# A change to a kernel

A Trainium2 kernel in Tile for eight cores. Each change is traced through the code before it is run; then its result is given, and at the end why.

## The inputs

From the reference program:

~~~python
D_MODEL = 1024
BATCH = 1
SEQ = 512
DEPTH = 1
HEAD_DIM = 64
N_HEADS_A = 8
N_HEADS_B = 8
WIDTH_A = N_HEADS_A * HEAD_DIM
WIDTH_B = N_HEADS_B * HEAD_DIM
ROPE_DIM = HEAD_DIM // 4
ROPE_THETA = 500000.0
IDX_HEADS = 8
IDX_DIM = 64
TOPK_MAX = 256
BLOCK_Q = 128
D_FF = 4 * D_MODEL
EPS = 1e-6
IN_SPLITS = (WIDTH_A, WIDTH_A, WIDTH_A,
             WIDTH_B, WIDTH_B, WIDTH_B,
             IDX_HEADS * IDX_DIM, IDX_DIM,
             IDX_HEADS,
             D_MODEL, D_MODEL)
IN_COLS = sum(IN_SPLITS)
kernel_name = "hybrid_dsa_stickbreaking_sqrelu_block"
_drawn_inputs = setup_float32
def setup_float32(seed: int = 0) -> dict:
    key = jax.random.key(0)
    ks = jax.random.split(key, 16)
    f32 = jnp.float32
    nrm = lambda k, shape, fan_in: jax.random.normal(k, shape, f32) * (fan_in ** -0.5)
    gain = lambda k: 1.0 + 0.05 * jax.random.normal(k, (DEPTH, D_MODEL), f32)
    return {
        "x": jax.random.normal(ks[0], (BATCH, SEQ, D_MODEL), f32),
        "c": jax.random.normal(ks[1], (BATCH, D_MODEL), f32),
        "w_ada": nrm(ks[2], (DEPTH, D_MODEL, 6 * D_MODEL), D_MODEL),
        "b_ada": 0.01 * jax.random.normal(ks[3], (DEPTH, 6 * D_MODEL), f32),
        "g_pre_mix": gain(ks[4]),
        "w_in": nrm(ks[5], (DEPTH, D_MODEL, IN_COLS), D_MODEL),
        "w_up_a": nrm(ks[6], (DEPTH, WIDTH_A, D_MODEL), WIDTH_A),
        "w_up_b": nrm(ks[7], (DEPTH, WIDTH_B, D_MODEL), WIDTH_B),
        "w_out": nrm(ks[8], (DEPTH, D_MODEL, D_MODEL), D_MODEL),
        "g_post_mix": gain(ks[9]),
        "g_pre_ffn": gain(ks[10]),
        "w_ff1": nrm(ks[11], (DEPTH, D_MODEL, D_FF), D_MODEL),
        "w_ff2": nrm(ks[12], (DEPTH, D_FF, D_MODEL), D_FF),
        "g_post_ffn": gain(ks[13]),
    }
def setup_float32(seed=0):
    import zlib
    import numpy as np
    out = dict(_drawn_inputs(seed))
    spreads = {}
    factors = {'b_ada': 2.92}
    for name, (base, spread) in spreads.items():
        noise = np.random.default_rng([zlib.crc32(name.encode()), seed]).standard_normal(out[name].shape)
        drawn = base * np.exp(spread * noise) if base else spread * noise
        out[name] = __import__('jax').numpy.asarray(drawn.astype(out[name].dtype))
    for name, factor in factors.items():
        out[name] = (out[name] * factor).astype(out[name].dtype)
    return out
def setup_inputs():
    return {k: jnp.asarray(v).astype(jnp.bfloat16) for k, v in setup_float32(0).items()}
~~~

## The kernel

This version passes the check below. Parts that the changes do not touch are left out, as marked.

~~~python
import numpy as np
import ml_dtypes
import concourse.bass as bass
import concourse.tile as tile
from concourse import mybir
AF = mybir.ActivationFunctionType
OP = mybir.AluOpType
AX = mybir.AxisListType
BF = mybir.dt.bfloat16
F32 = mybir.dt.float32
RG = [list(range(8))]
EPS = 1e-6
NEG = -1e30
bf16 = ml_dtypes.bfloat16
def input_shard_spec():
    R = ("core_a", "core_b", "hbm")
    return {
        "c": (None, R),
        "w_ada": (None, R, None),
        "w_ff1": (None, None, R),
        "w_ff2": (None, R, None),
    }
def _tables():
    half = 8
    inv = 500000.0 ** (-np.arange(0, 16, 2, dtype=np.float64) / 16)
    ang = np.arange(512, dtype=np.float64)[:, None] * inv[None, :]
    cos, sin = np.cos(ang), np.sin(ang)
    cs = np.zeros((128, 512))
    cs[0:64] = 1.0
    cs[0:8] = cos.T
    cs[8:16] = cos.T
    cs[64:72] = -sin.T
    cs[72:80] = sin.T
    k = np.arange(512)
    cm = np.where(k[None, :] <= k[:, None], 0.0, NEG)
    p = np.arange(128)
    d0 = ((p[:, None] < 64) & (p[:, None] == p[None, :] % 64)).astype(np.float64)
    d1 = ((p[:, None] >= 64) & (p[:, None] - 64 == p[None, :] % 64)).astype(np.float64)
    ntri = -(p[:, None] >= p[None, :]).astype(np.float64)
    nones = -np.ones((128, 128))
    bones = (p[:, None] // 64 == p[None, :] // 64).astype(np.float64)
    strict = np.where(p[None, :] > p[:, None], 0.0, NEG)
    pack = np.concatenate([np.eye(128), d0 + d1, d0, d1, ntri, nones, strict, bones], axis=1)
    c2 = np.zeros((2, 64, 512))
    c2[0] = 1.0
    c2[0, 0:8] = cos.T
    c2[0, 8:16] = cos.T
    c2[1, 0:8] = sin.T
    c2[1, 8:16] = -sin.T
    rot = np.concatenate([0.125 * c2, c2], axis=1).transpose(1, 0, 2).reshape(128, 1024)
    perm = np.zeros((128, 128))
    for b in (0, 64):
        for d in range(8):
            perm[b + d, b + d + 8] = 1.0
            perm[b + d + 8, b + d] = 1.0
    pack = np.concatenate([pack, perm], axis=1)
    return rot.astype(bf16), cs[0:80].astype(bf16), cm.astype(bf16), pack.astype(bf16), (p[:, None] % 32 == p[None, :] % 32).astype(np.float32)
def kernel(tc, ins, outs):
    nc = tc.nc
    out = outs[0][0]
    rot_np, cs_np, cm_np, pack_np, dsum_np = _tables()
    rot_d = nc.inline_tensor(rot_np, name="tbl_rot")
    cs_d = nc.inline_tensor(cs_np, name="tbl_cs")
    cm_d = nc.inline_tensor(cm_np, name="tbl_cm")
    pack_d = nc.inline_tensor(pack_np, name="tbl_pack")
    dsum_d = nc.inline_tensor(dsum_np, name="tbl_dsum")
    x_d = ins["x"][0]
    win_d = ins["w_in"][0]
    ET = mybir.EngineType
    chain = []
    def dep(a, b, why):
        tc.add_manual_dep(
            a.ins, b.ins.name,
            mybir.DependencyInfo(mybir.DependencyClass.Sync, mybir.DependencyReason.DATA),
            reason=why,
        )
    def load(dst, src, after=None):
        i = nc.sync.dma_start(out=dst, in_=src)
        if after is not None:
            dep(i, after, "pace")
        if len(chain) >= 2:
            dep(i, chain[-2], "pace")
        chain.append(i)
        return i
    def coll(o, i, kind, pat):
        sem = cc.sems[len(used)]
        used.append(sem)
        n = cc.remote_dma_broadcast_einops(o, i, remote_sem=sem, **{kind: pat})
        cc.wait_inc(sem, n, acquire=[o])
    def kslices(src):
        return src.rearrange("(k p) c -> p k c", p=128)
    with tc.sbuf_pool(name="sb", bufs=1) as sb:
        cur_pool = [sb]
        def T(shape, dt, name, **kw):
            return cur_pool[0].tile(shape, dt, name=name, **kw)
        def M(shape, dt, name, **kw):
            return sb.tile(shape, dt, name=name, **kw)
# ... lines 98 to 100 left out
        pmg = sb.tile([128, 8, 16], F32, name="pmg")
        kkg = sb.tile([64, 8, 512], BF, name="kkg")
        qg = sb.tile([64, 8, 64], BF, name="qg")
        vag = sb.tile([128, 8, 4, 64], BF, name="vag")
        obg = sb.tile([64, 8, 64], BF, name="obg")
        gg = sb.tile([128, 8, 2, 64], BF, name="gg")
        pmbg = sb.tile([128, 8, 32], F32, name="pmbg")
        used = []
        cc_cm = tc.collective(replica_groups=RG, sems=7, shared_outs=[t[:] for t in (pmg, qg, kkg, vag, obg, gg, pmbg)])
        cc = cc_cm.__enter__()
        pid = nc.sync.partition_id()
        r64 = pid * 64
        pidv = nc.vector.partition_id()
        craw = M([128, 1], BF, "craw")
        nc.scalar.dma_start(out=craw[:], in_=ins["c"][0].rearrange("(p o) -> p o", o=1))
        xt = [sb1.tile([128, 1024], BF, name=f"xt{i}") for i in range(4)]
        wadaA = sb1.tile([128, 2048], BF, name="wadaA")
        pack = M([128, 9, 128], BF, "pack")
        nc.sync.dma_start(out=xt[0][:], in_=x_d[0:128, :])
        nc.scalar.dma_start(out=pack[:, 0:2, :], in_=pack_d[:, 0:256].rearrange("p (a c) -> p a c", a=2))
        nc.sync.dma_start(out=wadaA[:], in_=ins["w_ada"][0][:, 0:2048])
        for i in range(1, 4):
            nc.sync.dma_start(out=xt[i][:], in_=x_d[128 * i:128 * i + 128, :])
        ident, dd, d0, d1, ntri, nones, strict, bones, perm = (pack[:, i, :] for i in range(9))
        vecr = [M([64, 128], BF, f"vecr{i}") for i in range(2)]
        for v in vecr:
            nc.vector.memset(v[:], 0.0)
        b_ada = ins["b_ada"][0].rearrange("(a c) -> a c", c=128)
        nc.scalar.dma_start(out=vecr[0][0:48, :], in_=b_ada)
        for t, o_, nm in ((0, 48, "g_pre_mix"), (1, 0, "g_post_mix"), (1, 8, "g_pre_ffn"), (1, 16, "g_post_ffn")):
            (nc.gpsimd if t else nc.scalar).dma_start(out=vecr[t][o_:o_ + 8, :], in_=ins[nm][0].rearrange("(a c) -> a c", c=128))
        wq = M([128, 8, 584], BF, "wq")
        def load_wq(i, after=None):
            return load(wq[:, 2 * i:2 * i + 2, :], kslices(win_d[256 * i:256 * i + 256, 3072:3656]), after)
        load_wq(0)
        cs = M([80, 512], BF, "cs")
        nc.sync.dma_start(out=cs[:], in_=cs_d[:, :])
        cm = M([128, 256], BF, "cm")
        csown = M([80, 64], BF, "csown")
        dsum = M([128, 128], F32, "dsum")
        eps = M([128, 1], F32, "eps")
        warm = M([128, 512], BF, "warm")
        nc.gpsimd.memset(warm[:], 0.0)
        nc.vector.memset(eps[:], EPS)
        wki = M([128, 8, 80], BF, "wki")
        wka = M([128, 8, 128], BF, "wka")
        rot = M([128, 2, 512], BF, "rot")
        wsi = M([128, 8, 11, 16], BF, "wsi")
        nc.gpsimd.memset(wsi[:, :, 8:11, :], 0.0)
        hT = M([128, 8, 512], BF, "hT")
        hTo = M([128, 8, 64], BF, "hTo")
        vecs = M([128, 88], F32, "vecs")
        modA = M([128, 16], F32, "modA")
        s1 = M([128, 8], F32, "s1")
        silu = M([128, 1], BF, "silu")
        with tc.psum_pool(name="p1", bufs=1) as p1, tc.manual_schedule(engines={ET.PE, ET.Activation, ET.DVE}):
            pwarm = p1.tile([128, 512], F32, name="pwarm")
            def dummy(n):
                for _ in range(n):
                    nc.tensor.matmul(pwarm[:], warm[:, 0:128], warm[:], start=True, stop=True)
            ss = M([128, 4], F32, "ss")
            nc.vector.memset(ss[:], 1.0)
            cden = M([128, 1], F32, "cden")
            nc.scalar.activation(cden[:], craw[:], AF.Exp, scale=-1.0)
            nc.vector.tensor_scalar(cden[:], cden[:], 1.0, None, op0=OP.add)
            nc.vector.reciprocal(cden[:], cden[:])
            nc.vector.tensor_tensor(silu[:], craw[:], cden[:], op=OP.mult)
            rstd = M([128, 4], F32, "rstd")
            junk = sb1.tile([128, 1024], BF, name="junk")
            junk2 = sb1.tile([128, 1024], BF, name="junk2")
            xn = [sb1.tile([128, 1024], BF, name=f"xn{i}") for i in range(4)]
            tpb = [[p1.tile([128, 4, 256], BF, name=f"tpb{h}{q}") for q in range(2)] for h in range(2)]
            pmod = p1.tile([128, 16], F32, name="pmod")
            pvec = p1.tile([128, 128], BF, name="pvec")
            pm = M([128, 16], F32, "pm")
            def sumsq(i):
                if i != 2:
                    nc.scalar.activation(junk[:], xt[i][:], AF.Square, accum_out=ss[:, i:i + 1])
                else:
                    nc.vector.scalar_tensor_tensor(junk2[:], xt[i][:], 1.0, xt[i][:], op0=OP.mult, op1=OP.mult, accum_out=ss[:, i:i + 1])
            def norm(i):
                nc.scalar.activation(rstd[:, i:i + 1], ss[:, i:i + 1], AF.Ln, scale=1.0 / 1024, bias=eps[:])
                nc.scalar.activation(rstd[:, i:i + 1], rstd[:, i:i + 1], AF.Exp, scale=-0.5)
                nc.vector.tensor_scalar(xn[i][:], xt[i][:], rstd[:, i:i + 1], None, op0=OP.mult)
            def xpose(i):
                for d in range(8):
                    nc.tensor.transpose(tpb[i // 2][d // 4][:, d % 4, 128 * (i % 2):128 * (i % 2) + 128], xn[i][:, 128 * d:128 * d + 128], ident)
            def vecT(t):
                nc.tensor.transpose(pvec[:, 64 * t:64 * t + 64], vecr[t][:], ident[0:64, 0:64])
            def evac(h):
                r = slice(256 * h, 256 * h + 256)
                for d in range(4):
                    nc.scalar.activation(hT[:, d, r], tpb[h][0][:, d, :], AF.Identity, scale=s1[:, d:d + 1], bias=modA[:, d:d + 1])
                for d in range(4, 8):
                    nc.vector.tensor_scalar(hT[:, d, r], tpb[h][1][:, d - 4, :], s1[:, d:d + 1], modA[:, d:d + 1], op0=OP.mult, op1=OP.add)
            dummy(7)
            sumsq(0)
            norm(0)
            for m in range(16):
                nc.tensor.matmul(pmod[:, m:m + 1], wadaA[:, 128 * m:128 * m + 128], silu[:], start=True, stop=True)
            nc.vector.tensor_copy(pm[:], pmod[:])
            coll(pmg[:], pm[:], "repeat", "R p f -> S p R f")
            xpose(0)
            vecT(0)
            sumsq(1)
            sumsq(2)
            norm(1)
            xpose(1)
            sumsq(3)
            nc.vector.tensor_copy(vecs[:, 0:64], pvec[:, 0:64])
            red = nc.vector.tensor_reduce(modA[:], pmg[:].rearrange("p r f -> p f r"), axis=AX.X, op=OP.add)
            nc.vector.tensor_tensor(modA[:], modA[:], vecs[:, 0:16], op=OP.add)
            nc.vector.scalar_tensor_tensor(s1[:], modA[:, 8:16], 1.0, vecs[:, 48:56], op0=OP.add, op1=OP.mult)
            norm(2)
            norm(3)
            xpose(2)
            xpose(3)
            vecT(1)
            evac(0)
            evac(1)
            dummy(3)
            nc.vector.tensor_copy(csown[:], cs[:, bass.ds(pidv * 64, 64)])
            nc.vector.tensor_copy(vecs[:, 64:88], pvec[:, 64:88])
            nc.vector.tensor_copy(hTo[:, 0:4, :], hT[:, 0:4, bass.ds(pidv * 64, 64)])
            nc.vector.tensor_copy(hTo[:, 4:8, :], hT[:, 4:8, bass.ds(pidv * 64, 64)])
        sb1_cm.__exit__(None, None, None)
        load_wq(1)
        load_wq(2)
        load_wq(3)
        nc.sync.dma_start(out=pack[:, 2:9, :], in_=pack_d[:, 256:1152].rearrange("p (a c) -> p a c", a=7))
        for h in range(2):
            nc.sync.dma_start(out=cm[64 * h:64 * h + 64, :], in_=cm_d[bass.ds(r64, 64), 256 * h:256 * h + 256])
        wqkb = M([128, 8, 128], BF, "wqkb")
        load(wqkb[:, :, 0:64], kslices(win_d[:, bass.ds(r64 + 1536, 64)]))
        load(wqkb[:, :, 64:128], kslices(win_d[:, bass.ds(r64 + 2048, 64)]))
        load(wka[:, :, 0:64], kslices(win_d[:, bass.ds(r64, 64)]))
        load(wka[:, :, 64:128], kslices(win_d[:, bass.ds(r64 + 512, 64)]))
        nc.sync.dma_start(out=rot[:], in_=rot_d[:, :].rearrange("p (a c) -> p a c", a=2))
        wvv = M([128, 8, 128], BF, "wvv")
        load(wvv[:, :, 0:64], kslices(win_d[:, bass.ds(r64 + 1024, 64)]))
        load(wvv[:, :, 64:128], kslices(win_d[:, bass.ds(r64 + 2560, 64)]))
        wga = M([128, 8, 128], BF, "wga")
        load(wga[:], kslices(win_d[:, bass.ds(pid * 128 + 3656, 128)]))
        wgb = M([128, 8, 128], BF, "wgb")
        load(wgb[:], kslices(win_d[:, bass.ds(pid * 128 + 4680, 128)]))
        wadaB = M([128, 4096], BF, "wadaB")
        for i in range(2):
            load(wadaB[:, 2048 * i:2048 * i + 2048], ins["w_ada"][0][:, 2048 + 2048 * i:4096 + 2048 * i])
        xr = M([128, 2, 256], BF, "xr")
        for j in range(4):
            nc.sync.dma_start(out=xr[32 * j:32 * j + 32, :, :], in_=x_d[bass.ds(r64, 64), 256 * j:256 * j + 256].rearrange("(a r) c -> r a c", a=2))
        wupb = M([128, 4, 1024], BF, "wupb")
        for i in range(2):
            load(wupb[:, 2 * i:2 * i + 2, :], kslices(ins["w_up_b"][0][256 * i:256 * i + 256, :]))
        nc.sync.dma_start(out=dsum[:], in_=dsum_d[:, :])
        wupa = M([128, 4, 1024], BF, "wupa")
        for i in range(2):
            load(wupa[:, 2 * i:2 * i + 2, :], kslices(ins["w_up_a"][0][256 * i:256 * i + 256, :]))
        wout = M([128, 8, 1024], BF, "wout")
        wf1 = M([128, 8, 512], BF, "wf1")
        wf2 = M([128, 4, 1024], BF, "wf2")
        load(wout[:, 0:2, :], kslices(ins["w_out"][0][0:256, :]))
        sb2_cm = tc.sbuf_pool(name="sb2", bufs=1, reuse_waits="tile")
        cur_pool[0] = sb2_cm.__enter__()
        p2_cm = tc.psum_pool(name="p2", bufs=1, reuse_waits="tile")
        p2 = p2_cm.__enter__()
        def bank(tag, bufs, dt=F32):
            return p2.tile([128, 512 if dt == F32 else 1024], dt, name="bank" + tag + ("b" if dt == BF else ""), tag=tag, bufs=bufs)
        W_ = lambda dt=F32: bank("w", 3, dt)
        Z_ = lambda: bank("z", 4)
        A_ = lambda: bank("a", 1)
        ms = tc.manual_schedule(engines={ET.PE, ET.Activation, ET.DVE, ET.Pool, ET.SP})
        ms.__enter__()
        KO = (0, 4, 1, 5, 2, 3, 6, 7)
        def proj(dst, w, ks=KO):
            for k in ks:
                nc.tensor.matmul(dst, w[:, k, :], hT[:, k, :], start=(k == KO[0]), stop=(k == KO[7]))
        for a in range(4):
            k = slice(2 * a, 2 * a + 2)
            nc.gpsimd.tensor_copy(wki[:, k, 0:64], wq[:, k, 512:576])
            nc.gpsimd.tensor_copy(wki[:, k, 64:72], wq[:, k, 520:528])
            nc.gpsimd.tensor_copy(wki[:, k, 72:80], wq[:, k, 512:520])
            wv = wq[:, k, 0:512].rearrange("p k (h d) -> p k h d", h=8)
            nc.gpsimd.tensor_copy(wsi[:, k, 0:8, 0:8], wv[:, :, :, 8:16])
            nc.gpsimd.tensor_copy(wsi[:, k, 0:8, 8:16], wv[:, :, :, 0:8])
        csq = csown[:].unsqueeze(1).to_broadcast([80, 4, 64])
        def q_heads(pq, w, ws, hs):
            for i, h in enumerate(hs):
                for n, k in enumerate(KO):
                    nc.tensor.matmul(pq[0:64, 64 * i:64 * i + 64], w[:, k, 64 * h:64 * h + 64], hTo[:, k, :], start=(n == 0), stop=(n == 7), skip_group_check=True)
                    nc.tensor.matmul(pq[64:128, 64 * i:64 * i + 64], ws[:, k, h:h + 4, :].rearrange("p h d -> p (h d)"), hTo[:, k, :], start=(n == 0), stop=(n == 7), skip_group_check=True)
        pk = W_()
        proj(pk[0:80, :], wki)
        kk0 = T([80, 512], BF, "kk0")
        nc.vector.tensor_tensor(kk0[:], pk[0:80, :], cs[:], op=OP.mult)
        pw = W_()
        for n, k in enumerate(KO):
            for e in range(2):
                nc.tensor.matmul(pw[64 * e:64 * e + 64, 0:8], hTo[:, k, :], wq[:, k, 576:584], start=(n == 0), stop=(n == 7), skip_group_check=True)
        wsc = T([128, 8], F32, "wsc")
        nc.scalar.copy(wsc[:], pw[:, 0:8])
        qqi = T([80, 8, 64], BF, "qqi")
        kki = T([80, 512], BF, "kki")
        pqs = []
        for g in range(2):
            pq = W_()
            q_heads(pq, wq, wsi, range(4 * g, 4 * g + 4))
            pqs.append(pq)
            if g == 0:
                pk2 = A_()
                nc.tensor.matmul(pk2[0:80, :], dd[0:80, 0:80], kk0[:], start=True, stop=True)
                nc.scalar.copy(kki[:], pk2[0:80, :])
            nc.vector.tensor_tensor(qqi[:, 4 * g:4 * g + 4, :], pq[0:80, 0:256].rearrange("p (h r) -> p h r", h=4), csq, op=OP.mult)
        dgw = T([128, 4, 128], BF, "dgw")
        for h in range(4):
            nc.vector.tensor_scalar(dgw[:, h, :], ident, wsc[:, 2 + h:3 + h], None, op0=OP.mult)
        pqk = W_()
        rel = T([128, 8, 256], BF, "rel")
        pss = []
        for g in (0, 1, 2, 3):
            ps = Z_()
            for hh in range(2):
                h = 2 * g + hh
                nc.tensor.matmul(ps[0:64, 256 * hh:256 * hh + 256], qqi[:, h, :], kki[:, 0:256], start=True, stop=True, skip_group_check=True)
                nc.tensor.matmul(ps[64:128, 256 * hh:256 * hh + 256], qqi[:, h, :], kki[:, 256:512], start=True, stop=True, skip_group_check=True)
            pss.append((g, ps))
        for g, ps in pss:
            if g in (1, 2):
                nc.scalar.activation(rel[:, 2 * g:2 * g + 2, :].rearrange("p a b -> p (a b)"), ps[:], AF.Relu)
            else:
                for hh in range(2):
                    h = 2 * g + hh
                    nc.vector.tensor_scalar(rel[:, h, :], ps[:, 256 * hh:256 * hh + 256], 0.0, wsc[:, h:h + 1], op0=OP.max, op1=OP.mult)
        pacc = A_()
        nc.tensor.matmul(pacc[:, 0:256], ident, cm[:], start=True, stop=False)
        order = (0, 1, 2, 3, 4, 5, 6, 7)
        for h in order:
            nc.tensor.matmul(pacc[:, 0:256], dgw[:, h - 2, :] if 2 <= h < 6 else ident, rel[:, h, :], start=False, stop=(h == order[-1]))
        proj(pqk[:], wqkb)
        S0 = T([128, 256], F32, "S0")
        nc.vector.tensor_copy(S0[:], pacc[:, 0:256])
        SA = T([128, 256], F32, "SA")
        SB = T([128, 256], F32, "SB")
        L = T([128, 128], F32, "L")
        cur, nxt = S0, SA
        Lsw = T([128, 128], F32, "Lsw")
        def swap(i, h):
            if i >= 0:
                nc.vector.tensor_copy(Lsw[64 * h:64 * h + 64, 8 * i:8 * i + 8], L[64 - 64 * h:128 - 64 * h, 8 * i:8 * i + 8])
        for i in range(16):
            nc.vector.max(out=L[:, 8 * i:8 * i + 8], in_=cur[:])
            swap(i - 1, 0)
            if i < 15:
                nc.vector.match_replace(out=nxt[:], in_to_replace=L[:, 8 * i:8 * i + 8], in_values=cur[:], imm_value=-3e38)
                cur, nxt = nxt, (SB if nxt is SA else SA)
            swap(i - 1, 1)
        swap(15, 0)
        swap(15, 1)
        Lm = T([128, 128], F32, "Lm")
        nc.vector.scalar_tensor_tensor(Lm[:], L[:], -9e29, Lsw[:, ::-1], op0=OP.max, op1=OP.max)
        thr = T([128, 1], F32, "thr")
        nc.vector.tensor_reduce(thr[:], Lm[:], axis=AX.X, op=OP.min)
        mb = T([128, 256], BF, "mb")
        nc.vector.tensor_scalar(mb[:], S0[:], thr[:], NEG, op0=OP.is_lt, op1=OP.mult)
        qb = T([64, 512], BF, "qb")
        kb = T([64, 512], BF, "kb")
        nc.scalar.activation(qb[:], pqk[0:64, :], AF.Copy, scale=0.125)
        nc.scalar.copy(kb[:], pqk[64:128, :])
        pka = W_()
        proj(pka[:], wka, KO[0:4])
        pz = [None] * 4
        sp = [None] * 4
        att = [None] * 4
        for j in range(3, -1, -1):
            W = 512 - 128 * j
            pz[j] = Z_()
            nc.tensor.matmul(pz[j][:, 0:W], kb[:, 128 * j:128 * j + 128], qb[:, 128 * j:512], start=True, stop=False, skip_group_check=True)
            nc.tensor.matmul(pz[j][:, 0:128], ident, strict, start=False, stop=True, skip_group_check=True)
        zs, zc = {}, {}
        for j in range(4):
            W = 512 - 128 * j
# ... lines 382 to 384 left out
        def sp_abs(j):
            nc.scalar.activation(zc[j][:], pz[j][:, 0:512 - 128 * j], AF.Abs)
        def sp_relu(j):
            nc.scalar.activation(zs[j][:], pz[j][:, 0:512 - 128 * j], AF.Relu)
        def sp_exp(j):
            nc.scalar.activation(zc[j][:], zc[j][:], AF.Exp, scale=-1.0)
        def sp_ln(j):
            nc.scalar.activation(zc[j][:], zc[j][:], AF.Ln, bias=1.0)
            nc.gpsimd.tensor_tensor(sp[j][:], zc[j][:], zs[j][:], op=OP.add)
        sp_abs(3)
        sp_relu(3)
# ... lines 396 to 401 left out
        sp_ln(2)
        proj(pka[:], wka, KO[4:8])
        kaf = T([128, 512], F32, "kaf")
        kr = T([128, 2, 512], BF, "kr")
        nc.scalar.copy(kaf[:], pka[:])
        for e in range(2):
            nc.gpsimd.tensor_tensor(kr[:, e, :], kaf[:], rot[:, e, :], op=OP.mult)
        sp_relu(1)
        sp_exp(1)
# ... lines 411 to 415 left out
        vb = T([128, 4, 64], BF, "vb")
        pvv = W_()
        for t in range(4):
            for k in range(8):
                nc.tensor.matmul(pvv[:, 128 * t:128 * t + 128], hT[:, k, 128 * t:128 * t + 128], wvv[:, k, :], start=(k == 0), stop=(k == 7))
        eg = T([128, 2, 512], F32, "eg")
        sg = T([128, 2, 512], BF, "sg")
        def gate_act(g):
            nc.scalar.activation(eg[:, g, :], pg[g][:], AF.Exp, scale=-1.0)
            nc.scalar.activation(eg[:, g, :], eg[:, g, :], AF.Ln, bias=1.0)
            nc.scalar.activation(sg[:, g, :], eg[:, g, :], AF.Exp, scale=-1.0)
        pg = [W_(), None]
        proj(pg[0][:], wga, KO[0:4])
        pka2 = A_()
        nc.tensor.matmul(pka2[:], ident, kr[:, 0, :], start=True, stop=False)
        nc.tensor.matmul(pka2[:], perm, kr[:, 1, :], start=False, stop=True)
        proj(pg[0][:], wga, KO[4:8])
        pvw = pvv[:].rearrange("p (t c) -> p t c", t=4)
        nc.scalar.copy(va[:], pvw[:, :, 0:64])
        nc.scalar.copy(vb[:], pvw[:, :, 64:128])
        sp_ln(0)
        kka = T([64, 512], BF, "kka")
        qqa = T([64, 512], BF, "qqa")
        nc.scalar.copy(qqa[:], pka2[0:64, :])
        nc.scalar.copy(kka[:], pka2[64:128, :])
        coll(qg[:], qqa[:].rearrange("p (s f) -> p s f", s=8), "rearrange", "R p S f -> S p R f")
        coll(kkg[:], kka[:], "repeat", "R p f -> S p R f")
        coll(vag[:], va[:], "repeat", "R p t c -> S p R t c")
        pg[1] = W_()
        proj(pg[1][:], wgb)
        gate_act(0)
        for j in range(3, -1, -1):
            W = 512 - 128 * j
            nc.tensor.matmul(pz[j][:, 0:W], ntri, sp[j][:], start=False, stop=(j == 3), skip_group_check=True)
            for jj in range(j + 1, 4):
                o_ = 128 * (jj - j)
                nc.tensor.matmul(pz[j][:, o_:W], nones, sp[jj][:], start=False, stop=(jj == 3), skip_group_check=True)
            att[j] = T([128, W], BF, f"att{j}")
            nc.scalar.activation(att[j][:], pz[j][:, 0:W], AF.Exp)
        nc.scalar.activation(eg[:, 1, :], pg[1][:], AF.Exp, scale=-1.0)
        pmB = W_()
        for m in range(32):
            nc.tensor.matmul(pmB[:, m:m + 1], wadaB[:, 128 * m:128 * m + 128], silu[:], start=True, stop=True)
        pmb = T([128, 32], F32, "pmb")
        pob = A_()
        for j in range(4):
            nc.tensor.matmul(pob[0:64, 128 * j:512], vb[:, j, :], att[j][:], start=(j == 0), stop=(j == 3), skip_group_check=True)
        nc.scalar.activation(eg[:, 1, :], eg[:, 1, :], AF.Ln, bias=1.0)
        ob = T([64, 512], BF, "ob")
        obc = nc.scalar.copy(ob[:], pob[0:64, :])
        for i in range(1, 4):
            load(wout[:, 2 * i:2 * i + 2, :], kslices(ins["w_out"][0][256 * i:256 * i + 256, :]), obc if i == 1 else None)
        for i in range(2):
            load(wf1[:, 4 * i:4 * i + 4, :], kslices(ins["w_ff1"][0][512 * i:512 * i + 512, :]))
        for i in range(2):
            load(wf2[:, 2 * i:2 * i + 2, :], kslices(ins["w_ff2"][0][256 * i:256 * i + 256, :]))
        nc.scalar.copy(pmb[:], pmB[:, 0:32])
        nc.scalar.activation(sg[:, 1, :], eg[:, 1, :], AF.Exp, scale=-1.0)
        st = [M([128, 4], F32, f"st{a}") for a in range(2)]
        jka = M([128, 256], BF, "jka")
# ... lines 476 to 484 left out
        for t in range(4):
            p_ = Z_()
            for e in range(2):
                nc.tensor.matmul(p_[64 * e:64 * e + 64, :], qg[:, 2 * t + e, :], kkg[:, 2 * t + e, :], start=True, stop=False, skip_group_check=True)
            pl.append(p_)
        pdm = W_()
        nc.tensor.matmul(pdm[:], warm[:, 0:128], warm[:], start=True, stop=True)
        for t in range(4):
            nc.tensor.matmul(pl[t][:, 0:256], d0, mb[:], start=False, stop=False, skip_group_check=True)
            nc.tensor.matmul(pl[t][:, 256:512], d1, mb[:], start=False, stop=True, skip_group_check=True)
        nmx, p, pT = ([None] * 4 for _ in range(3))
        sm = T([128, 4], F32, "sm")
        def soft(t):
            nmx[t] = T([128, 1], F32, f"nmx{t}")
            nc.vector.tensor_reduce(nmx[t][:], pl[t][:], axis=AX.X, op=OP.max, negate=True)
            p[t] = T([128, 512], BF, f"p{t}")
            nc.scalar.activation(p[t][:], pl[t][:], AF.Exp, bias=nmx[t][:], accum_out=sm[:, t:t + 1])
        def back(t):
            ptp = W_(BF) if t < 3 else bank("a", 1, BF)
            for kt in range(4):
                nc.tensor.transpose(ptp[:, 128 * kt:128 * kt + 128], p[t][:, 128 * kt:128 * kt + 128], ident)
            return ptp
        def pv_evac(t, ptp):
            pT[t] = T([128, 4, 128], BF, f"pT{t}")
            if t == 3:
                nc.scalar.copy(pT[t][:].rearrange("p a b -> p (a b)"), ptp[:, 0:512])
            else:
                nc.vector.tensor_copy(pT[t][:].rearrange("p a b -> p (a b)"), ptp[:, 0:512])
        def pv_mm(t, po):
            for e in range(2):
                for kt in range(4):
                    nc.tensor.matmul(po[64 * e:64 * e + 64, 64 * t:64 * t + 64], vag[:, 2 * t + e, kt, :], pT[t][:, kt, 64 * e:64 * e + 64], start=(kt == 0), stop=(kt == 3), skip_group_check=True)
        soft(0)
        soft(1)
# ... lines 519 to 522 left out
        for e in range(2):
            nc.gpsimd.tensor_copy(ob2[64 * e:64 * e + 64, :, :], obv[:, :, e, :])
        modB = M([128, 32], F32, "modB")
        r4 = T([128, 4, 32], F32, "r4")
        nc.gpsimd.tensor_tensor(r4[:], pmbg[:, 0:4, :], pmbg[:, 4:8, :], op=OP.add)
        nc.gpsimd.tensor_tensor(r4[:, 0:2, :], r4[:, 0:2, :], r4[:, 2:4, :], op=OP.add)
        nc.gpsimd.tensor_tensor(modB[:], r4[:, 0, :], r4[:, 1, :], op=OP.add)
        nc.gpsimd.tensor_tensor(modB[:], modB[:], vecs[:, 16:48], op=OP.add)
        s2 = M([128, 8], F32, "s2")
        nc.gpsimd.tensor_scalar(s2[:], modB[:, 16:24], 1.0, None, op0=OP.add)
        nc.gpsimd.tensor_tensor(s2[:], s2[:], vecs[:, 72:80], op=OP.mult)
        sh2 = M([128, 8], BF, "sh2")
        nc.gpsimd.tensor_copy(sh2[:], modB[:, 8:16])
        gcol = M([128, 16], BF, "gcol")
        nc.gpsimd.tensor_tensor(gcol[:, 0:8], modB[:, 0:8], vecs[:, 64:72], op=OP.mult)
        nc.gpsimd.tensor_tensor(gcol[:, 8:16], modB[:, 24:32], vecs[:, 80:88], op=OP.mult)
        pyb = Z_()
        def yb(cts):
            for ct in cts:
                for t in range(4):
                    nc.tensor.matmul(pyb[:, 64 * ct:64 * ct + 64], wupb[:, t, 128 * ct:128 * ct + 128], ob2[:, t, :], start=(t == 0), stop=(t == 3))
# ... lines 544 to 577 left out
        G = M([128, 2, 256], F32, "G")
# ... lines 579 to 585 left out
        sb2_cm.__exit__(None, None, None)
        sb3_cm = tc.sbuf_pool(name="sb3", bufs=1, reuse_waits="tile")
        cur_pool[0] = sb3_cm.__enter__()
        hg = [T([128, 8, 8, 32], BF, f"hg{a}") for a in range(2)]
# ... lines 590 to 595 left out
        used.clear()
        p3_cm = tc.psum_pool(name="p3", bufs=1, reuse_waits="tile")
        p2 = p3_cm.__enter__()
        ms = tc.manual_schedule(engines={ET.PE, ET.Activation, ET.DVE, ET.Pool})
        ms.__enter__()
        H = range(2)
        y = [bank("y", 2) for _ in H]
        ps = bank("s", 1)
# ... lines 604 to 610 left out
        for a in H:
            for k in range(8):
                for j in range(4):
                    nc.tensor.matmul(y[a][32 * j:32 * j + 32, 0:256], mT[:, k, 32 * a:32 * a + 32], wout[:, k, 256 * j:256 * j + 256], start=(k == 0), stop=(k == 7), skip_group_check=True, tile_position=(0, 32 * j))
        def rstd(dst, src):
            nc.scalar.activation(dst, src, AF.Ln, scale=1.0 / 1024, bias=eps[:])
            nc.scalar.activation(dst, dst, AF.Exp, scale=-0.5)
        def act_sq(a):
            nc.scalar.activation(jka[:], y[a][:, 0:256], AF.Square, accum_out=st[a][:, 0:1])
            nc.scalar.activation(jka[:], yG[a][:], AF.Square, accum_out=st[a][:, 1:2])
        def stats(a):
            nc.tensor.matmul(ps[:, 4 * a:4 * a + 4], dsum[:], st[a][:], start=True, stop=True, skip_group_check=True)
        def gain1(a):
            nc.vector.tensor_tensor(yG[a][:], y[a][:, 0:256], G[:, 0, :], op=OP.mult)
        def cross(a):
            nc.vector.scalar_tensor_tensor(jkd[:], yG[a][:], 2.0, xr[:, a, :], op0=OP.mult, op1=OP.mult, accum_out=st[a][:, 2:3])
        def quad(a):
            nc.vector.scalar_tensor_tensor(rs[a][:, 2:3], cf[a][:, 0:1], rs[a][:, 0:1], cf[a][:, 1:2], op0=OP.mult, op1=OP.add)
            nc.vector.scalar_tensor_tensor(rs[a][:, 3:4], rs[a][:, 2:3], rs[a][:, 0:1], cf[a][:, 2:3], op0=OP.mult, op1=OP.add)
        def resid(a):
            nc.vector.scalar_tensor_tensor(x1[a][:], yG[a][:], rs[a][:, 0:1], xr[:, a, :], op0=OP.mult, op1=OP.add)
        def norm2(a):
            nc.vector.tensor_scalar(hn[a][:], x1[a][:], rs[a][:, 1:2], None, op0=OP.mult)
            for g in H:
                nc.tensor.transpose(pt[g][:, 128 * a:128 * a + 128], hn[a][:, 128 * g:128 * g + 128], ident)
        pd = bank("u", 3)
        def warmup(n):
            for _ in range(n):
                nc.tensor.matmul(pd[:], warm[:, 0:128], warm[:], start=True, stop=True)
        def send_h2(a):
            hv = h2[a][:].rearrange("p (j g) f -> p g j f", g=2)
            nc.vector.tensor_copy(hv[:, 0], pt[0][:, 128 * a:128 * a + 128].rearrange("p (j f) -> p j f", j=4))
            nc.scalar.copy(hv[:, 1], pt[1][:, 128 * a:128 * a + 128].rearrange("p (j f) -> p j f", j=4))
            coll(hg[a][:], h2[a][:], "repeat", "R p t f -> S p R t f")
        wf1s = T([128, 8, 512], BF, "wf1s")
        def wscale(eng, k):
            if eng is nc.scalar:
                eng.activation(wf1s[:, k, :], wf1[:, k, :], AF.Copy, scale=s2[:, k:k + 1])
            else:
                eng.tensor_scalar(wf1s[:, k, :], wf1[:, k, :], s2[:, k:k + 1], None, op0=OP.mult)
# ... lines 651 to 692 left out
        def ff1(a, cp):
            pu = bank("u", 3)
            for ci in H:
                c = 2 * cp + ci
                for k in range(8):
                    nc.tensor.matmul(pu[:, 256 * ci:256 * ci + 256], wf1s[:, k, 128 * c:128 * c + 128], hg[a][:, :, k, :], start=(k == 0), stop=(k == 7))
            for ci in H:
                nc.scalar.activation(ur[:, 2 * cp + ci, :], pu[:, 256 * ci:256 * ci + 256], AF.Relu, bias=b1[:, 2 * cp + ci:2 * cp + ci + 1])
            nc.vector.tensor_tensor(u2[a][:, 2 * cp:2 * cp + 2, :], ur[:, 2 * cp:2 * cp + 2, :], ur[:, 2 * cp:2 * cp + 2, :], op=OP.mult)
# ... lines 702 to 724 left out
        def reduce_rows(a, g):
            for r in range(8):
                nc.tensor.matmul(pf[a][:, 128 * g:128 * g + 128], zr[a][g][:, r, :, :].rearrange("p t f -> p (t f)"), ident, start=(r == 0), stop=(r == 7))
        def reduce_part(jp):
            src = zl if jp else zr[1][1][:, :, 0:2, :]
            for r in range(8):
                nc.tensor.matmul(pf[1][64 * jp:64 * jp + 64, 128:256], src[:, r, :, :].rearrange("p t f -> p (t f)"), ident, start=(r == 0), stop=(r == 7), skip_group_check=True)
        pG = [T([128, 256], F32, f"pG{a}") for a in H]
        ob16 = [T([128, 256], BF, f"ob16{a}") for a in H]
        def final1(a):
            nc.scalar.activation(jka[:], pf[a][:, 0:256], AF.Square, accum_out=rs[a][:, 4:5])
        def final2(a):
            nc.tensor.matmul(psf[:, a:a + 1], dsum[:], rs[a][:, 4:5], start=True, stop=True, skip_group_check=True)
            nc.vector.tensor_tensor(pG[a][:], pf[a][:, 0:256], G[:, 1, :], op=OP.mult)
            rstd(rs[a][:, 5:6], psf[:, a:a + 1])
            nc.vector.scalar_tensor_tensor(ob16[a][:], pG[a][:], rs[a][:, 5:6], x1[a][:], op0=OP.mult, op1=OP.add)
            for h in H:
                coll(og[a][64 * h:64 * h + 64], ob16[a][64 * h:64 * h + 64, :], "repeat", "R p f -> S p R f")
# ... lines 743 to 772 left out
~~~

## The check

Each version is built for the chip and then run in the instruction-level simulator with its race detector on. The run must end, and the outputs must be finite and agree with the reference within bounds. A version can fail by a data race, a semaphore race, a deadlock, NaN or inf, wrong values, a read of memory that it has not written, or a refusal by the build. The simulator fills memory that was never written with NaN and refuses most reads of bytes that still belong to an earlier tile. Tile gives a tile its slot at its first write; tiles of one tag take their slots in the order in which the code first writes them, while other ready work may be reordered; a deadlock over slots is found when the kernel is built.

## Change 1, to the kernel above

~~~diff
--- before.py
+++ after.py
@@ -47,7 +47,7 @@
     c2[0, 8:16] = cos.T
     c2[1, 0:8] = sin.T
     c2[1, 8:16] = -sin.T
-    rot = np.concatenate([0.125 * c2, c2], axis=1).transpose(1, 0, 2).reshape(128, 1024)
+    rot = np.concatenate([c2, c2], axis=1).transpose(1, 0, 2).reshape(128, 1024)
     perm = np.zeros((128, 128))
     for b in (0, 64):
         for d in range(8):
@@ -131,12 +131,14 @@
             (nc.gpsimd if t else nc.scalar).dma_start(out=vecr[t][o_:o_ + 8, :], in_=ins[nm][0].rearrange("(a c) -> a c", c=128))
         wq = M([128, 8, 584], BF, "wq")
         def load_wq(i, after=None):
-            return load(wq[:, 2 * i:2 * i + 2, :], kslices(win_d[256 * i:256 * i + 256, 3072:3656]), after)
+            r = nc.sync.dma_start(out=wq[:, 2 * i:2 * i + 2, :], in_=kslices(win_d[256 * i:256 * i + 256, 3072:3656]))
+            if after is not None:
+                dep(r, after, "pace")
+            return r
         load_wq(0)
         cs = M([80, 512], BF, "cs")
-        nc.sync.dma_start(out=cs[:], in_=cs_d[:, :])
         cm = M([128, 256], BF, "cm")
-        csown = M([80, 64], BF, "csown")
+        rotown = M([128, 2, 64], BF, "rotown")
         dsum = M([128, 128], F32, "dsum")
         eps = M([128, 1], F32, "eps")
         warm = M([128, 512], BF, "warm")
@@ -145,8 +147,6 @@
         wki = M([128, 8, 80], BF, "wki")
         wka = M([128, 8, 128], BF, "wka")
         rot = M([128, 2, 512], BF, "rot")
-        wsi = M([128, 8, 11, 16], BF, "wsi")
-        nc.gpsimd.memset(wsi[:, :, 8:11, :], 0.0)
         hT = M([128, 8, 512], BF, "hT")
         hTo = M([128, 8, 64], BF, "hTo")
         vecs = M([128, 88], F32, "vecs")
@@ -169,7 +169,7 @@
             junk = sb1.tile([128, 1024], BF, name="junk")
             junk2 = sb1.tile([128, 1024], BF, name="junk2")
             xn = [sb1.tile([128, 1024], BF, name=f"xn{i}") for i in range(4)]
-            tpb = [[p1.tile([128, 4, 256], BF, name=f"tpb{h}{q}") for q in range(2)] for h in range(2)]
+            tpb = [p1.tile([128, 2, 512], BF, name=f"tpb{i}") for i in range(4)]
             pmod = p1.tile([128, 16], F32, name="pmod")
             pvec = p1.tile([128, 128], BF, name="pvec")
             pm = M([128, 16], F32, "pm")
@@ -184,23 +184,24 @@
                 nc.vector.tensor_scalar(xn[i][:], xt[i][:], rstd[:, i:i + 1], None, op0=OP.mult)
             def xpose(i):
                 for d in range(8):
-                    nc.tensor.transpose(tpb[i // 2][d // 4][:, d % 4, 128 * (i % 2):128 * (i % 2) + 128], xn[i][:, 128 * d:128 * d + 128], ident)
+                    nc.tensor.transpose(tpb[d // 2][:, d % 2, 128 * i:128 * i + 128], xn[i][:, 128 * d:128 * d + 128], ident)
             def vecT(t):
                 nc.tensor.transpose(pvec[:, 64 * t:64 * t + 64], vecr[t][:], ident[0:64, 0:64])
-            def evac(h):
-                r = slice(256 * h, 256 * h + 256)
-                for d in range(4):
-                    nc.scalar.activation(hT[:, d, r], tpb[h][0][:, d, :], AF.Identity, scale=s1[:, d:d + 1], bias=modA[:, d:d + 1])
-                for d in range(4, 8):
-                    nc.vector.tensor_scalar(hT[:, d, r], tpb[h][1][:, d - 4, :], s1[:, d:d + 1], modA[:, d:d + 1], op0=OP.mult, op1=OP.add)
+            def evac(eng, d, r=slice(0, 512)):
+                src = tpb[d // 2][:, d % 2, r]
+                if eng is nc.scalar:
+                    eng.activation(hT[:, d, r], src, AF.Identity, scale=s1[:, d:d + 1], bias=modA[:, d:d + 1])
+                else:
+                    eng.tensor_scalar(hT[:, d, r], src, s1[:, d:d + 1], modA[:, d:d + 1], op0=OP.mult, op1=OP.add)
             dummy(7)
             sumsq(0)
             norm(0)
             for m in range(16):
                 nc.tensor.matmul(pmod[:, m:m + 1], wadaA[:, 128 * m:128 * m + 128], silu[:], start=True, stop=True)
-            nc.vector.tensor_copy(pm[:], pmod[:])
+            pmc = nc.vector.tensor_copy(pm[:], pmod[:])
             coll(pmg[:], pm[:], "repeat", "R p f -> S p R f")
             xpose(0)
+            dummy(4)
             vecT(0)
             sumsq(1)
             sumsq(2)
@@ -216,17 +217,24 @@
             xpose(2)
             xpose(3)
             vecT(1)
-            evac(0)
-            evac(1)
-            dummy(3)
-            nc.vector.tensor_copy(csown[:], cs[:, bass.ds(pidv * 64, 64)])
+            dummy(2)
+            for d in range(2):
+                evac(nc.scalar, d, slice(0, 256))
+            for d in range(2):
+                evac(nc.scalar, d, slice(256, 512))
+            for d in range(2, 4):
+                evac(nc.scalar, d)
+            for d in range(4, 8):
+                evac(nc.vector, d)
             nc.vector.tensor_copy(vecs[:, 64:88], pvec[:, 64:88])
             nc.vector.tensor_copy(hTo[:, 0:4, :], hT[:, 0:4, bass.ds(pidv * 64, 64)])
             nc.vector.tensor_copy(hTo[:, 4:8, :], hT[:, 4:8, bass.ds(pidv * 64, 64)])
         sb1_cm.__exit__(None, None, None)
-        load_wq(1)
+        load_wq(1, pmc)
+        nc.sync.dma_start(out=cs[:], in_=cs_d[:, :])
         load_wq(2)
-        load_wq(3)
+        chain.append(load_wq(3))
+        nc.sync.dma_start(out=rot[:], in_=rot_d[:, :].rearrange("p (a c) -> p a c", a=2))
         nc.sync.dma_start(out=pack[:, 2:9, :], in_=pack_d[:, 256:1152].rearrange("p (a c) -> p a c", a=7))
         for h in range(2):
             nc.sync.dma_start(out=cm[64 * h:64 * h + 64, :], in_=cm_d[bass.ds(r64, 64), 256 * h:256 * h + 256])
@@ -235,7 +243,6 @@
         load(wqkb[:, :, 64:128], kslices(win_d[:, bass.ds(r64 + 2048, 64)]))
         load(wka[:, :, 0:64], kslices(win_d[:, bass.ds(r64, 64)]))
         load(wka[:, :, 64:128], kslices(win_d[:, bass.ds(r64 + 512, 64)]))
-        nc.sync.dma_start(out=rot[:], in_=rot_d[:, :].rearrange("p (a c) -> p a c", a=2))
         wvv = M([128, 8, 128], BF, "wvv")
         load(wvv[:, :, 0:64], kslices(win_d[:, bass.ds(r64 + 1024, 64)]))
         load(wvv[:, :, 64:128], kslices(win_d[:, bass.ds(r64 + 2560, 64)]))
@@ -271,7 +278,7 @@
         A_ = lambda: bank("a", 1)
         ms = tc.manual_schedule(engines={ET.PE, ET.Activation, ET.DVE, ET.Pool, ET.SP})
         ms.__enter__()
-        KO = (0, 4, 1, 5, 2, 3, 6, 7)
+        KO = (4, 0, 1, 5, 6, 2, 7, 3)
         def proj(dst, w, ks=KO):
             for k in ks:
                 nc.tensor.matmul(dst, w[:, k, :], hT[:, k, :], start=(k == KO[0]), stop=(k == KO[7]))
@@ -280,49 +287,45 @@
             nc.gpsimd.tensor_copy(wki[:, k, 0:64], wq[:, k, 512:576])
             nc.gpsimd.tensor_copy(wki[:, k, 64:72], wq[:, k, 520:528])
             nc.gpsimd.tensor_copy(wki[:, k, 72:80], wq[:, k, 512:520])
-            wv = wq[:, k, 0:512].rearrange("p k (h d) -> p k h d", h=8)
-            nc.gpsimd.tensor_copy(wsi[:, k, 0:8, 0:8], wv[:, :, :, 8:16])
-            nc.gpsimd.tensor_copy(wsi[:, k, 0:8, 8:16], wv[:, :, :, 0:8])
-        csq = csown[:].unsqueeze(1).to_broadcast([80, 4, 64])
-        def q_heads(pq, w, ws, hs):
-            for i, h in enumerate(hs):
-                for n, k in enumerate(KO):
-                    nc.tensor.matmul(pq[0:64, 64 * i:64 * i + 64], w[:, k, 64 * h:64 * h + 64], hTo[:, k, :], start=(n == 0), stop=(n == 7), skip_group_check=True)
-                    nc.tensor.matmul(pq[64:128, 64 * i:64 * i + 64], ws[:, k, h:h + 4, :].rearrange("p h d -> p (h d)"), hTo[:, k, :], start=(n == 0), stop=(n == 7), skip_group_check=True)
         pk = W_()
         proj(pk[0:80, :], wki)
         kk0 = T([80, 512], BF, "kk0")
         nc.vector.tensor_tensor(kk0[:], pk[0:80, :], cs[:], op=OP.mult)
+        pq = W_()
+        for t in range(4):
+            for n, k in enumerate(KO):
+                nc.tensor.matmul(pq[:, 64 * t:64 * t + 64], wq[:, k, 128 * t:128 * t + 128], hTo[:, k, :], start=(n == 0), stop=(n == 7))
+        nc.vector.tensor_copy(rotown[:], rot[:, :, bass.ds(pidv * 64, 64)])
+        qr = T([128, 2, 4, 64], BF, "qr")
+        for e in range(2):
+            nc.vector.tensor_tensor(qr[:, e, :, :], pq[:, 0:256].rearrange("p (t r) -> p t r", t=4), rotown[:, e:e + 1, :].to_broadcast([128, 4, 64]), op=OP.mult)
+        pk2 = A_()
+        nc.tensor.matmul(pk2[:], dd[0:80, :], kk0[:], start=True, stop=True)
+        kki = T([128, 512], BF, "kki")
+        nc.scalar.copy(kki[:], pk2[:])
         pw = W_()
         for n, k in enumerate(KO):
             for e in range(2):
                 nc.tensor.matmul(pw[64 * e:64 * e + 64, 0:8], hTo[:, k, :], wq[:, k, 576:584], start=(n == 0), stop=(n == 7), skip_group_check=True)
         wsc = T([128, 8], F32, "wsc")
         nc.scalar.copy(wsc[:], pw[:, 0:8])
-        qqi = T([80, 8, 64], BF, "qqi")
-        kki = T([80, 512], BF, "kki")
-        pqs = []
-        for g in range(2):
-            pq = W_()
-            q_heads(pq, wq, wsi, range(4 * g, 4 * g + 4))
-            pqs.append(pq)
-            if g == 0:
-                pk2 = A_()
-                nc.tensor.matmul(pk2[0:80, :], dd[0:80, 0:80], kk0[:], start=True, stop=True)
-                nc.scalar.copy(kki[:], pk2[0:80, :])
-            nc.vector.tensor_tensor(qqi[:, 4 * g:4 * g + 4, :], pq[0:80, 0:256].rearrange("p (h r) -> p h r", h=4), csq, op=OP.mult)
+        pq2 = Z_()
+        for e in range(2):
+            nc.tensor.matmul(pq2[:, 0:256], perm if e else ident, qr[:, e, :, :].rearrange("p t r -> p (t r)"), start=(e == 0), stop=(e == 1))
+        qqi = T([128, 4, 64], BF, "qqi")
+        nc.scalar.copy(qqi[:].rearrange("p t r -> p (t r)"), pq2[:, 0:256])
         dgw = T([128, 4, 128], BF, "dgw")
         for h in range(4):
             nc.vector.tensor_scalar(dgw[:, h, :], ident, wsc[:, 2 + h:3 + h], None, op0=OP.mult)
         pqk = W_()
         rel = T([128, 8, 256], BF, "rel")
         pss = []
+        proj(pqk[:], wqkb, KO[0:3])
         for g in (0, 1, 2, 3):
             ps = Z_()
             for hh in range(2):
-                h = 2 * g + hh
-                nc.tensor.matmul(ps[0:64, 256 * hh:256 * hh + 256], qqi[:, h, :], kki[:, 0:256], start=True, stop=True, skip_group_check=True)
-                nc.tensor.matmul(ps[64:128, 256 * hh:256 * hh + 256], qqi[:, h, :], kki[:, 256:512], start=True, stop=True, skip_group_check=True)
+                for kh in range(2):
+                    nc.tensor.matmul(ps[64 * kh:64 * kh + 64, 256 * hh:256 * hh + 256], qqi[64 * hh:64 * hh + 64, g, :], kki[64 * hh:64 * hh + 64, 256 * kh:256 * kh + 256], start=True, stop=True, skip_group_check=True)
             pss.append((g, ps))
         for g, ps in pss:
             if g in (1, 2):
@@ -336,7 +339,7 @@
         order = (0, 1, 2, 3, 4, 5, 6, 7)
         for h in order:
             nc.tensor.matmul(pacc[:, 0:256], dgw[:, h - 2, :] if 2 <= h < 6 else ident, rel[:, h, :], start=False, stop=(h == order[-1]))
-        proj(pqk[:], wqkb)
+        proj(pqk[:], wqkb, KO[3:8])
         S0 = T([128, 256], F32, "S0")
         nc.vector.tensor_copy(S0[:], pacc[:, 0:256])
         SA = T([128, 256], F32, "SA")
@@ -436,7 +439,7 @@
         sp_ln(0)
         kka = T([64, 512], BF, "kka")
         qqa = T([64, 512], BF, "qqa")
-        nc.scalar.copy(qqa[:], pka2[0:64, :])
+        nc.scalar.activation(qqa[:], pka2[0:64, :], AF.Copy, scale=0.125)
         nc.scalar.copy(kka[:], pka2[64:128, :])
         coll(qg[:], qqa[:].rearrange("p (s f) -> p s f", s=8), "rearrange", "R p S f -> S p R f")
         coll(kkg[:], kka[:], "repeat", "R p f -> S p R f")
~~~

### Trace

1. The hunks, in order.
   - `rot` table: the q half loses its 0.125.
   - `load_wq`: leaves the pacing chain and may take an `after`. The `cs` load moves later, `csown` becomes `rotown` [128,2,64], and `wsi` and its memset go.
   - `tpb`: four [128,2,512] BF tiles, indexed by `d // 2`. `xpose` and `evac` are rewritten to match.
   - `pmc` names the copy of `pmod`. `dummy(4)` and `dummy(2)` are added and `dummy(3)` goes.
   - Loads: `load_wq(1, pmc)`, then `cs`, `load_wq(2)`, `load_wq(3)` appended to `chain`, then `rot` early.
   - `KO` is a new order.
   - Index q path: `pq` (tag w), `qr`, `pk2` (a), `kki` [128,512], `pw` (w), `pq2` (z), `qqi` [128,4,64].
   - Scores: K=64 matmuls from partitions `64*hh`, written to `ps[64*kh:...]`. `proj(pqk)` is split 3 + 5.
   - `qqa` takes scale 0.125.

2. Does the scale still reach the right operands? `rot` rows 0–63 multiply q and rows 64–127 multiply k in `kr`. The 0.125 is now in `nc.scalar.activation(qqa[:], pka2[0:64, :], AF.Copy, scale=0.125)`, and `kka` stays unscaled. A power of two moves through bf16 exactly. The index path also wants unscaled rotation, as `cs` had. Closed.

3. Could the DMA hunk leave bytes unwritten or form a cycle? `cs` is loaded before `kk0` reads it, and `rot` before `rotown` and `kr` read it; Tile orders both by tile access. `load_wq(1)` waits for `pmc`, which needs `wadaA` and `silu`, and their loads are traced earlier. None of them needs wq slice 1. `chain` holds one entry, from `load_wq(3)`, when `wqkb` starts, so `len(chain) >= 2` is false there and the pacing begins one load later. No cycle.

4. Do the new `tpb` tiles fit? 2 × 512 × 2 bytes is 2048, one bank each. With `pwarm`, `pmod` and `pvec` that makes 7 of 8 banks. Transpose (i=0,d=0) writes `tpb[0][:,0,0:128]`, (1,3) writes `tpb[1][:,1,128:256]` and (3,7) writes `tpb[3][:,1,384:512]`: 32 disjoint blocks. Each is an even, aligned bf16 run, and nothing accumulates on them.

5. Does `evac` read everything, without ScalarE and VectorE meeting in a bank? ScalarE reads d=0,1 in two halves and then 2,3, which are `tpb[0]` and `tpb[1]`. VectorE reads d=4..7, which are `tpb[2]` and `tpb[3]`. The banks are disjoint, all four row tiles are transposed earlier in the code, and the eight rows of `hT` are all written. The added dummies write only `pwarm`, from `warm`, which is set earlier. Closed.

6. Is the new `KO` a permutation? (4,0,1,5,6,2,7,3) holds 0..7 once each. The first is 4 (start) and the last is 3 (stop). `proj(pqk, KO[0:3])` does 4,0,1 and the later call does 5,6,2,7,3. What runs between them writes the `ps` and `pacc` banks, so the open group in `pqk` keeps its bits.

7. Is the rotation right? `pq[:, 64t:64t+64]` holds head 2t on partitions 0–63 and 2t+1 on 64–127. `qr[:,0]` is q·cos. `qr[:,1]` is q·sin on rows 0–7 and −q·sin on 8–15 of each half. `perm` swaps these rows, giving −q[8:16]·sin and +q[0:8]·sin, which is the rotation that `cs` gives k. `dd[0:80,:]` has ones where p%64 equals the column%64, so `pk2` repeats the rotated k in both 64-row halves. One more bf16 rounding falls on q, which is small. All operands exist: `perm` and `ident` come from `pack`, and `rotown` is written before `qr`.

8. Do the slots close? Tag w goes pk, pq, pw, then `pqk`, which takes a slot that `kk0`'s read of `pk` frees. Tag z goes `pq2`, ps0, ps1, ps2, then ps3, which takes the slot freed by the copy into `qqi`; ps0 already needs that copy. Tag a: `pk2` is read by `kki` before `pacc`. No cycle. Space falls: `wsi`'s 2816 bytes go, against small growth in `rotown` and `qr`.

9. Do the score matmuls keep PSUM safe? For g=0:
   - hh=0, kh=0: reads `qqi[0:64,0,:]` and writes `ps[0:64, 0:256]`.
   - hh=0, kh=1: the same rows write `ps[64:128, 0:256]`.
   - hh=1, kh=0: reads `qqi[64:128,0,:]` and writes `ps[0:64, 256:512]`.
   - hh=1, kh=1: writes `ps[64:128, 256:512]`.

   The contraction rows come from the operands' start partitions, so hh=0 lies in row tile 0 and hh=1 in row tile 64. Both write one bank, 2 KiB of `ps`, and on the same quadrants: 0–1 for kh=0, 2–3 for kh=1. The columns are disjoint, but a bank conflict goes by bank × quadrant.

10. Does queue order close it? The Trainium skill's TensorE page says matmuls on different row groups run concurrently, starting a few nanoseconds apart. Its PSUM page says that two TensorE writes from different row tiles of one tiling mode into one bank × quadrant raise the collision error at 4 or more fp32 columns, and that software must order them. Here there are 256 columns. Issue order and in-order completion do not keep the two writes apart in time.

11. Is there any wait or other instruction between? The four matmuls are adjacent in `for hh ... for kh`. Second to third, hh=0,kh=1 → hh=1,kh=0, changes both row and column tile, and hh=0,kh=0 is still near. Tile gives two TensorE instructions queue order only, and row tiles are its named exception. The same holds for g=1, 2 and 3. The old code used K=80 from partition 0 for every score matmul, so one row tile wrote the bank. The finding stands: unordered writes from two row tiles into each `ps` bank.

12. Does the remainder add another fault? `rel` reads `ps` with the same layout as before: head 2g+hh at columns 256·hh, and key half by partition half. The start flags clear the bank's bits only; each score group is a single matmul, so no partial sum is lost. Values would be right without the collision.

13. Weighing. Arithmetic, slots, loads and bank counts close. One fault remains, on every schedule that keeps this PE order: the hh=0 and hh=1 score matmuls meet in one bank and quadrant from different row tiles. The forecast is a PSUM bank conflict reported as a race. The doubt is whether the simulator's detector models row-tile concurrency; if it takes the PE as serial, the version would pass.

Verdict before the run: it fails with a data race (chance of passing: 36 in 100).

### Result

The version failed with a data race.

~~~text
concourse.bass_interp.WorkerRaceCondition: Worker process crashed during simulation: 1 (exit code 1), 2 (exit code 1), 3 (exit code 1), 4 (exit code 1), 5 (exit code 1), 6 (exit code 1), 7 (exit code 1), 8 (exit code 1)
Worker 1 raised bass_rust.PsumBankConflict: PSUM bank conflict (core 0): PE WRITE(bankz_431) and the earlier PE WRITE(bankz_431) both use PSUM bank 7, partitions 0-31, and nothing orders them: the earlier instruction is PE instruction #252 and engine PE is only synchronized with PE instructions through #244. PSUM collision: two Tensor Engine matmuls from different row tiles (stationary operands at SBUF partitions 0 and 64, tiling mode 64x64) write the same PSUM bank quadrant (partitions 0-63 and 0-63) without ordering. The PE array runs different row tiles of one tiling mode concurrently; on t [cut]
Prior Instruction I-432 :  PE Matmult out=[dt.float32@bankz_431_set:[[512, 64], [1, 256]]] in=[dt.bfloat16@kki_395_set:[[512, 64], [1, 256]], dt.bfloat16@qqi_419_set:[[256, 64], [1, 64]]] start_tensor_calc=True stop_tensor_calc=True tile_size=(64, 64) tile_position=(0, 0) ldweights=False  layer=timed_kernel
Current Instruction I-434 :  PE Matmult out=[dt.float32@bankz_431_set+256:[[512, 64], [1, 256]]] in=[dt.bfloat16@kki_395_set+32768:[[512, 64], [1, 256]], dt.bfloat16@qqi_419_set+16384:[[256, 64], [1, 64]]] start_tensor_calc=True stop_tensor_calc=True tile_size=(64, 64) tile_position=(64, 0) ldweights=False  layer=timed_kernel
Prior Instruction Traceback:
File "kernel.py", line 328, in kernel
nc.tensor.matmul(ps[64 * kh:64 * kh + 64, 256 * hh:256 * hh + 256], qqi[64 * hh:64 * hh + 64, g, :], kki[64 * hh:64 * hh + 64, 256 * kh:256 * kh + 256], start=True, stop=True, skip_group_check=True)
~~~

## Trying a fix

Steps 9 to 11 found it. Prior I-432 is hh=0, kh=0 at tile_position (0, 0); current I-434 is hh=1, kh=0 at (64, 0). Both write `bankz_431`, bank 7, partitions 0-63, unordered; the message is cut after "on t". A repair needs one row tile per bank, so heads of one parity must share it.

~~~diff
--- before.py
+++ after.py
@@ -321,18 +321,19 @@
         rel = T([128, 8, 256], BF, "rel")
         pss = []
+        HS = ((0, 6), (2, 4), (3, 5), (1, 7))
         proj(pqk[:], wqkb, KO[0:3])
         for g in (0, 1, 2, 3):
             ps = Z_()
-            for hh in range(2):
+            for i, h in enumerate(HS[g]):
+                r = slice(64 * (h % 2), 64 * (h % 2) + 64)
                 for kh in range(2):
-                    nc.tensor.matmul(ps[64 * kh:64 * kh + 64, 256 * hh:256 * hh + 256], qqi[64 * hh:64 * hh + 64, g, :], kki[64 * hh:64 * hh + 64, 256 * kh:256 * kh + 256], start=True, stop=True, skip_group_check=True)
+                    nc.tensor.matmul(ps[64 * kh:64 * kh + 64, 256 * i:256 * i + 256], qqi[r, h // 2, :], kki[r, 256 * kh:256 * kh + 256], start=True, stop=True, skip_group_check=True)
             pss.append((g, ps))
         for g, ps in pss:
             if g in (1, 2):
-                nc.scalar.activation(rel[:, 2 * g:2 * g + 2, :].rearrange("p a b -> p (a b)"), ps[:], AF.Relu)
+                nc.scalar.activation(rel[:, 2:6, :].rearrange("p (a e) b -> p e a b", e=2)[:, g - 1], ps[:].rearrange("p (a b) -> p a b", a=2), AF.Relu)
             else:
-                for hh in range(2):
-                    h = 2 * g + hh
-                    nc.vector.tensor_scalar(rel[:, h, :], ps[:, 256 * hh:256 * hh + 256], 0.0, wsc[:, h:h + 1], op0=OP.max, op1=OP.mult)
+                for i, h in enumerate(HS[g]):
+                    nc.vector.tensor_scalar(rel[:, h, :], ps[:, 256 * i:256 * i + 256], 0.0, wsc[:, h:h + 1], op0=OP.max, op1=OP.mult)
         pacc = A_()
         nc.tensor.matmul(pacc[:, 0:256], ident, cm[:], start=True, stop=False)
~~~

Banks now hold heads (0,6), (2,4), (3,5) and (1,7): two written from row tile 0 and two from row tile 64. Bank count and slot order stay. ScalarE still writes heads 2 to 5 of `rel`, which `dgw` scales, and VectorE the other four, so `pacc` sums the same terms in the same order. The risk left is a later fault of the change that the collision hid, or the extra bf16 rounding on q moving the top-k choice. Chance of passing: 85 in 100.

The patched version passed the check.

The run confirms that one row tile per `ps` bank clears the conflict and that the values hold; the patched version was not run on a chip. The patch cures the fault. "A repair needs one row tile per bank" is too strict: the message objects to writes "without ordering", so a wait between the row tiles would serve too, and the rule goes by bank quadrant, so row tiles that write different quadrants of one bank do not break it. The patch gives up the alternation of row tiles: eight matmuls from partition 0 now precede eight from partition 64.

## Why change 1 failed

The rule stands on the Trainium skill's PSUM page: two matmuls from different row tiles of one tiling mode may not write one bank quadrant unordered, whatever their columns. Before the change every score matmul read K=80 from partition 0, so one row tile wrote each bank.

A chip would be harmed: the page measured error 1004 at 4 or more columns, and here there are 256. The failing version on a chip: not run.

The trace in hindsight. The forecast was right. Steps 9 to 11 decided it, and they hold: the two row tiles, the shared bank and quadrants, and queue order alone between the matmuls. The result settles the doubt in step 13: the detector does model row-tile concurrency. The deciding steps rest on no left-out line. The trace named no second fault, and the patched version, which keeps the rest of the change, showed none in the check.

To carry over. When a change makes matmuls of one tiling mode read operands that start at different partitions, such as 0 and 64, check that the different row tiles never write the same PSUM bank quadrant unordered; disjoint columns and queue order do not separate them.
